# A change to a kernel

A Trainium2 kernel in raw Bass. Each change is traced through the code before it is run; then its result is given, and at the end why.

## The inputs

From the reference program:

~~~python
D_MODEL = 1024
BATCH = 1
SEQ = 2048
DEPTH = 1
DEC_BATCH = 8
DEC_SEQ = 4
PAST_LEN = 16384
PAGE_SIZE = 128
W_A = D_MODEL // 2
HGRN_EXPAND = 128
H_A = W_A // HGRN_EXPAND
DK = HGRN_EXPAND
DV = W_A // H_A
CHUNK = 32
W_B = D_MODEL // 2
POOL_WINDOWS = (2, 4, 8, 16)
N_POOL_GROUPS = len(POOL_WINDOWS)
G_B = W_B // N_POOL_GROUPS
POOL_BUF = max(POOL_WINDOWS) - 1
D_IN = 4 * W_A + 2 * W_B + 2 * D_MODEL
EPS = 1e-6
kernel_name = 'hgrn2_pool_gated_hybrid_step'
_drawn_inputs = setup_inputs
def setup_inputs(seed: int = 0) -> dict:
    key = jax.random.key(seed)
    ks = jax.random.split(key, 14)
    nrm = lambda k, s: jax.random.normal(k, s, jnp.float32)
    return {
        'x_prompt': nrm(ks[0], (BATCH, SEQ, D_MODEL)),
        'x_sample': nrm(ks[1], (DEC_BATCH, DEC_SEQ, D_MODEL)),
        'state_hgrn': 0.5 * nrm(ks[2], (DEPTH, DEC_BATCH, H_A, DK, DV)),
        'state_pool': nrm(ks[3], (DEPTH, DEC_BATCH, POOL_BUF, W_B)),
        'norm_g': 1.0 + 0.02 * nrm(ks[4], (DEPTH, D_MODEL)),
        'w_in': nrm(ks[5], (DEPTH, D_MODEL, D_IN)) * D_MODEL ** -0.5,
        'lb_logits': 0.1 * nrm(ks[6], (DEPTH + 1, W_A)),
        'hgrn_norm_g': 1.0 + 0.02 * nrm(ks[7], (DEPTH, DV)),
        'w_proj_a': nrm(ks[8], (DEPTH, W_A, D_MODEL)) * W_A ** -0.5,
        'w_pool': nrm(ks[9], (DEPTH, N_POOL_GROUPS, G_B, G_B)) * G_B ** -0.5,
        'pool_scale': 1.0 + 0.1 * nrm(ks[10], (DEPTH, W_B)),
        'w_proj_b': nrm(ks[11], (DEPTH, W_B, D_MODEL)) * W_B ** -0.5,
        'w_out': nrm(ks[12], (DEPTH, D_MODEL, D_MODEL)) * D_MODEL ** -0.5,
        'final_norm_g': 1.0 + 0.02 * nrm(ks[13], (D_MODEL,)),
    }
def setup_inputs(seed=0):
    import zlib
    import numpy as np
    out = dict(_drawn_inputs(seed))
    spreads = {}
    factors = {}
    for name, (base, spread) in spreads.items():
        noise = np.random.default_rng([zlib.crc32(name.encode()), seed]).standard_normal(out[name].shape)
        drawn = base * np.exp(spread * noise) if base else spread * noise
        out[name] = __import__('jax').numpy.asarray(drawn.astype(out[name].dtype))
    for name, factor in factors.items():
        out[name] = (out[name] * factor).astype(out[name].dtype)
    return out
~~~

## The kernel

This version passes the check below. Parts that the changes do not touch are left out, as marked.

~~~python
from contextlib import ExitStack
import numpy as np
import concourse.bass as bass
from concourse import mybir
F32 = mybir.dt.float32
F32R = mybir.dt.float32r
U32 = mybir.dt.uint32
ALU = mybir.AluOpType
ACT = mybir.ActivationFunctionType
P = 128
D = 1024
KD = D // P
# ... lines 13 to 15 left out
T = 416
TILES = (SEQ + SAMPLE) // T
H = 4
G = 4
CHUNK = 32
NG = 3
PT = T - SAMPLE
BUF = 15
WINDOWS = (2, 4, 8, 16)
EPS = 1e-6
QSCALE = float(P) ** -0.5
RAW = 2
# ... lines 28 to 34 stand in the diff
UNITS += [("ma", 0), ("mb", 0)]
for _j in range(1, KD):
    UNITS += [("ma", _j), ("mb", _j), ("y", _j - 1)]
UNITS += [("y", KD - 1)]
UNITS += [("out", _j) for _j in range(KD)]
NU = len(UNITS)
# ... lines 41 to 46 left out
NZ = 4
# ... lines 48 to 55 left out
for _s in range(NU):
# ... lines 57 to 67 left out
C_N = 29
# ... lines 69 to 77 left out
TAIL = [slice(0, T // 2), slice(T // 2, T)]
RC_FIRST = G + 1
YNORM = 4
SPLIT_SOONER = [4 * _h + 5 for _h in range(H)]
OUTPUT_SLOT = (5, 6, 7, 9)
def step_kernel(nc, xT, w_all, consts, w_pool, s_in, buf_in, yT, sp_out, pp_out, ss_out, ps_out):
    with ExitStack() as ctx:
        start = (int(nc.sbuf_base) + 63) // 64 * 64
        top = [start]
        def put(name, shape, dt=F32, at=None, parts=P):
            size = 4 * int(np.prod(shape))
            if at is None:
                at = top[0]
                top[0] += (size + 31) // 32 * 32
            return nc.alloc_sbuf_tensor_at(name, [parts, *shape], dt, offset=at)
        def region(size):
            at = top[0]
            top[0] += (size + 31) // 32 * 32
            return at
        B = 4 * T
        BS = (B + 255) // 256 * 256
# ... lines 99 to 106 stand in the diff
        hlo = [put(f"hlo{k}", [T], F32R, h_at + (KD + k) * BS) for k in range(KD)]
        pads = [h_at + k * BS + B for k in range(2 * KD)]
        def pad(name, shape):
            assert 4 * int(np.prod(shape)) <= BS - B
            return put(name, shape, F32, pads.pop())
        y_at = region(2 * KD * BS)
        yhi = [put(f"yhi{k}", [T], F32R, y_at + k * BS) for k in range(KD)]
        ylo = [put(f"ylo{k}", [T], F32R, y_at + (KD + k) * BS) for k in range(KD)]
        begin_at(160)
        r1 = region(16 * B)
        mhi = [put(f"mhi{k}", [T], F32R, r1 + k * B) for k in range(KD)]
        mlo = [put(f"mlo{k}", [T], F32R, r1 + (KD + k) * B) for k in range(KD)]
        r2 = region(KD * B)
        xin = put("xin", [KD, T], F32, r2)
        own = region(2 * B)
# ... lines 122 to 136 left out
        r3 = region(10 * B + 128)
# ... lines 138 to 143 left out
        bg_own = region(B)
# ... lines 145 to 152 left out
        xsq_at = region(2 * B)
        xsq = [put(f"xsq{i}", [T], F32, xsq_at + i * B) for i in range(2)]
        xacc_at = region(B)
        xacc = put("xacc", [T], F32, xacc_at)
        sqh_at = region(B)
# ... lines 158 to 161 left out
        xr_at = region(KD * B)
        xres = put("xres", [KD, T], F32, xr_at)
        s0 = [put(f"s0_{i}", [NB, P], F32, at) for i, at in enumerate((r3 + 4 * 4 * P, y_at + (KD + 5) * BS))]
        snew = [put(f"snew{i}", [NB, P], F32, at) for i, at in enumerate((r3 + 4 * B, xr_at + 4 * NB * P))]
        ktm_at = region(4 * 4 * P)
        ktm = put("ktm", [4, P], F32, ktm_at)
        ks = put("ks", [P], F32R, ktm_at + 3 * 4 * P)
        so_at = [r3 + 7 * B, xr_at + 2 * 4 * NB * P]
        so = [put(f"so{i}", [2, P], F32, at) for i, at in enumerate(so_at)]
        vs = [put(f"vs{i}", [P], F32R, at + 2 * 4 * P) for i, at in enumerate(so_at)]
        vtm = put("vtm", [4, P])
# ... lines 173 to 179 stand in the diff
        kj4 = put("kj4", [NG, 4, CHUNK])
        q4 = [put(f"q4_{i}", [NG, 4, CHUNK]) for i in range(2)]
        wph, wplo = put("wph", [G, P], F32R, kj_at), put("wplo", [G, P], F32R, kj_at + 4 * G * P)
        assert kj_at + 8 * G * P <= top[0]
        pooled_hi = [put(f"pooled_hi{i}", [T], F32R, hg[names.index(n)]) for i, n in enumerate(("e1", "e2"))]
        pooled_lo = [put(f"pooled_lo{i}", [T], F32R, hg[names.index(n)]) for i, n in enumerate(("e4", "e30"))]
# ... lines 186 to 200 left out
        cst = pad("cst", [C_N])
# ... lines 202 to 214 left out
        assert top[0] <= nc.sbuf_usable_end, (top[0], nc.sbuf_usable_end)
        lb0, oml, noml = lb[:, 0], lb[:, 1], lb[:, 2]
        Z = [ctx.enter_context(nc.psum_tensor(f"Z{i}", [P, 512], F32)) for i in range(NZ)]
        B4, B5, B6, B7 = [ctx.enter_context(nc.psum_tensor(f"B{i}", [P, 512], F32)) for i in range(4, 8)]
        k_mem = nc.dram_tensor("k_blocks", (T, P), F32, kind="Internal").ap()
        v_mem = nc.dram_tensor("v_blocks", (T, P), F32, kind="Internal").ap()
# ... lines 221 to 227 stand in the diff
        s0_landed, buf_landed = [sem(f"s0_landed{i}") for i in range(2)], sem("buf_landed")
        y_stored, snew_stored, ends_stored = sem("y_stored"), sem("snew_stored"), sem("ends_stored")
        acc_done, tk_done, sc_done = sem("acc_done"), sem("tk_done"), sem("sc_done")
        p_done, o_done, ssq_done, mix_done = sem("p_done"), sem("o_done"), sem("ssq_done"), sem("mix_done")
        xssq_done, yssq_done = sem("xssq_done"), sem("yssq_done")
        whi_made, sq_made, sg_made, sb_made = sem("whi_made"), sem("sq_made"), sem("sg_made"), sem("sb_made")
        logf_made, exp_made, osq_made, rst_made = sem("logf_made"), sem("exp_made"), sem("osq_made"), sem("rst_made")
        xsq_made, xrs_made, hhi_made = sem("xsq_made"), sem("xrs_made"), sem("hhi_made")
        yhi_made, mhi_made, ysq_made, yrs_made = sem("yhi_made"), sem("mhi_made"), sem("ysq_made"), sem("yrs_made")
        lbe_made = sem("lbe_made")
        wlo_made, kin_made, b_made, d_made = sem("wlo_made"), sem("kin_made"), sem("b_made"), sem("d_made")
        q_made, s_made, s0_copied, og_made = sem("q_made"), sem("s_made"), sem("s0_copied"), sem("og_made")
        t1_made, ylo_made, rc_used, pooled_made = sem("t1_made"), sem("ylo_made"), sem("rc_used"), sem("pooled_made")
        hist_kept, ybm_made, mlo_made = sem("hist_kept"), sem("ybm_made"), sem("mlo_made")
        h32_made, hlo_made, y_made, vms_made = sem("h32_made"), sem("hlo_made"), sem("y_made"), sem("vms_made")
        lb_made, zeroed, ptmp_made = sem("lb_made"), sem("zeroed"), sem("ptmp_made")
        wph_made, wplo_made, pmh_made, pml_made = sem("wph_made"), sem("wplo_made"), sem("pmh_made"), sem("pml_made")
        x0_summed, scaled, tail_read = sem("x0_summed"), sem("scaled"), sem("tail_read")
        kj_made, dq_made = sem("kj_made"), sem("dq_made")
        kt_made, k_kept, ktm_landed = sem("kt_made"), sem("k_kept"), sem("ktm_landed")
        v_scaled, v_kept, vtm_landed = sem("v_scaled"), sem("v_kept"), sem("vtm_landed")
        ssplit, xsplit, ysplit = sem("ssplit"), sem("xsplit"), sem("ysplit")
        ssplit_hi, xsplit_hi, ysplit_hi = sem("ssplit_hi"), sem("xsplit_hi"), sem("ysplit_hi")
        k_made, win_made, merged = sem("k_made"), sem("win_made"), sem("merged")
        xacc_made, yacc_made, masks = sem("xacc_made"), sem("yacc_made"), sem("masks")
        smasks, so_done, so_made, kh_made, split_k, split_v = (sem("smasks"), sem("so_done"), sem("so_made"), sem("kh_made"),
                                                               sem("split_k"),
                                                      sem("split_v"))
        tail_made, tail_squared, tail_summed = sem("tail_made"), sem("tail_squared"), sem("tail_summed")
        z_read = [sem(f"z_read{i}") for i in range(NZ)]
        b4_read, b5_read = sem("b4_read"), sem("b5_read")
        def first(t):
            return t == 0
        def rows(g, j):
            r = 3 - j if g == 1 else j
            return slice(r * CHUNK, (r + 1) * CHUNK)
# ... lines 264 to 267 left out
        def z_bank(kind, i):
            return Z[ACC[(kind, i)] % NZ]
        def z_sem(kind, i):
            return z_read[ACC[(kind, i)] % NZ]
        def z_done(t, kind, i):
            return nth(t, NA // NZ, ACC[(kind, i)] // NZ)
        def b4_done(t, use, h):
# ... lines 275 to 289 stand in the diff
            return t * H + h * (3 if last else 1) + i + 1
        def k_value(t, last, h):
            return 32 * t * H + (16 if last else 32) * (h + 1)
        def win_value(t, last, g, level, sample=False):
            before = sum(range(1, g + 1)) * (2 if last else 1)
            return t * 10 + before + (2 * level + sample if last else level) + 1
        def pooled_value(t, last, g):
            return t * G + g + 1
# ... lines 298 to 316 stand in the diff
                        if s == 4 * h + 7:
                            values_out(t, h)
                        if s == 4 * h + 8:
                            keys_out(t, last, h)
                        if s == 4 * h + 9:
                            values_in(t, last, h)
                            keys_in(t, last, h)
                    n = s + RAW
                    if (n < NU or not last) and not (first(t) and n < FIRST):
                        sp.wait_ge(wlo_made, nth(t, NU, s))
                        sp.dma_start(wraw[n % RAW][:], w_all[n % NU]).then_inc(w_landed[n % RAW], 16)
# ... lines 328 to 330 left out
                    if s == 13 and not first(t):
                        y_store(t - 1)
                    if s == 6 and last:
                        sp.wait_ge(ysplit, t)
                        sp.dma_start(s0[0][:], s_in[0]).then_inc(s0_landed[0], 16)
                        sp.wait_ge(acc_done, t * NA)
# ... lines 337 to 352 left out
                if last:
# ... lines 354 to 358 left out
                    for lo, hi in parts:
                        sp.wait_ge(y_made, t * KD + hi)
                        sp.dma_start(yT[t, :, lo:hi, :], xres[:, lo:hi, :]).then_inc(y_stored, 16)
# ... lines 362 to 405 left out
        def _(pe):
            def three(out, parts, k_rhs, first, final):
                (wh, wl), (xh, xl) = parts, k_rhs
                pe.matmul(out, wh, xh, start=first, stop=False)
                pe.matmul(out, wh, xl, start=False, stop=False)
                return pe.matmul(out, wl, xh, start=False, stop=final)
            def small(t, last, s):
                for h in range(H):
# ... lines 414 to 418 left out
                    if s == base + 7:
# ... lines 420 to 430 left out
                        for g in range(NG):
# ... lines 432 to 437 left out
                            for j in (3, 0, 1, 2):
                                c = slice(g * P + j * CHUNK, g * P + (j + 1) * CHUNK)
# ... lines 440 to 444 left out
                    if s == base + 8:
# ... lines 446 to 449 left out
                        elif last:
# ... lines 451 to 455 left out
                        for g in range(NG):
                            mm = pe.matmul(B6[:, g * P:(g + 1) * P], ktm[:, g, :], vtm[:, g, :], start=True, stop=True)
                        if not last:
                            mm = pe.matmul(B6[:, 3 * P:4 * P], ktm[:, 3, :], vtm[:, 3, :], start=True, stop=True)
                        mm.then_inc(p_done, 1)
# ... lines 461 to 469 left out
                if s in MIX_SLOT:
# ... lines 471 to 475 left out
                    elif g == 0:
                        pe.wait_ge(ybm_made, t * G)
                    elif g == 1:
# ... lines 479 to 487 left out
                if s == YNORM and not first(t):
# ... lines 489 to 492 left out
            def sample_states(t, h):
# ... lines 494 to 498 left out
                for b in range(NB):
                    r, j = divmod(b, 4)
                    mm = pe.matmul(B6[j * CHUNK:(j + 1) * CHUNK, r * P:(r + 1) * P], q2[h % 2][:, PT:T],
                                   s0[h % 2][:, b, :], start=True, stop=True)
                mm.then_inc(so_done, 1)
# ... lines 504 to 517 left out
            def sum_squares(bank, what, final=True):
                pe.matmul(bank[:, 0:T], ones_r[:], sqh[:], start=True, stop=False)
                return pe.matmul(bank[:, 0:T], ones_r[:], sql[what][:], start=False, stop=final)
            def outputs(t, last, h):
                pe.wait_ge(b4_read, b4_done(t, "scores", h))
                pe.wait_ge(b5_read, b5_done(t, "o", h) - 1)
                for g in range(3):
                    c = slice(g * P, (g + 1) * P)
# ... lines 526 to 537 left out
                if not last:
                    mm = pe.matmul(B5[:, PT:T], s_all[:, 3, :], q2[h % 2][:, PT:T], start=False, stop=True,
                                   skip_group_check=True)
                if last:
                    pe.wait_ge(smasks, SMASKS)
                    for r in range(2):
                        mm = pe.matmul(B5[:, PT:T], so[h // 2][:, r, :], sel[r][:].rearrange("p b n -> p (b n)"),
                                       start=False, stop=(r == 1), skip_group_check=True)
                mm.then_inc(o_done, 1)
            def product(t, s, acc, blocks):
                opened(t, acc)
                out = Z[ACC[acc] % NZ][:, 0:T]
                for i, (k, hi, lo, ready, value) in enumerate(blocks):
                    if ready is not None:
                        pe.wait_ge(ready, value)
                    mm = part(s, out, k, hi, lo, i == 0, i == len(blocks) - 1)
                mm.then_inc(acc_done, 1)
            def opened(t, acc):
                n = ACC[acc]
                pe.wait_ge(z_read[n % NZ], t * (NA // NZ) + n // NZ)
            def part(s, out, k, hi, lo, first, final):
                c = slice(k * P, (k + 1) * P)
                return three(out, (whi[s % RING][:, c], wlo[s % RING][:, c]), (hi[:], lo[:]), first, final)
            def tile(t, last):
                for s, (kind, i) in enumerate(UNITS):
# ... lines 563 to 573 stand in the diff
                        def ready(k):
                            return (ylo_made, nth(t, 8, Y_ORDER.index(k))) if i == 0 else (None, None)
                        product(t, s, ("ya", i), [(k, yhi[k], ylo[k], *ready(k)) for k in range(4)])
                        product(t, s, ("yb", i), [(k, yhi[k], ylo[k], *ready(k)) for k in range(4, 8)])
                    elif kind == "out" and i < 2:
                        if i == 0:
                            pe.wait_ge(wlo_made, nth(t, NU, s + 1))
                            for u in range(2):
                                opened(t, ("out", u))
                                for k in range(KD - 1):
                                    if u == 0:
                                        pe.wait_ge(mlo_made, nth(t, KD, k))
                                    part(s + u, Z[ACC[("out", u)] % NZ][:, 0:T], k, mhi[k], mlo[k], k == 0, False)
                            pe.wait_ge(mlo_made, nth(t, KD, KD - 1))
                            for u in range(2):
                                part(s + u, Z[ACC[("out", u)] % NZ][:, 0:T], KD - 1, mhi[KD - 1], mlo[KD - 1], False,
                                     True).then_inc(acc_done, 1)
                    elif kind == "out":
                        product(t, s, (kind, i), [(k, mhi[k], mlo[k], None, None) for k in range(KD)])
                    else:
                        product(t, s, (kind, i), [
                            (k, hhi[k], hlo[k], *((hlo_made, nth(t, KD, k)) if s == 0 else (None, None)))
# ... lines 596 to 630 stand in the diff
                    mm = pe.matmul(B4[:, 0:T], ones_r[:].bitcast(F32), h0[i][:], start=(i == 0), stop=(i == 1))
                mm.then_inc(xssq_done, 1)
            pe.wait_ge(zeroed, ZEROED)
            for _ in range(WARM):
                pe.matmul(B5[:, 0:PT], ones_r[:].bitcast(F32), at_sb[:, 0:PT], start=True, stop=True)
            tile(0, False)
            for t in range(1, TILES - 1):
                tile(t, False)
            tile(TILES - 1, True)
        @block.scalar
# ... lines 641 to 647 stand in the diff
                if k >= 3:
                    act.wait_ge(xacc_made, nth(t, KD - 1, k - 3))
                act.activation(xacc[:] if k == 0 else xsq[k % 2][:], xin[:, k, :],
                               ACT.Square).then_inc(xsq_made, 1)
            def x_norm(value, out):
                act.wait_ge(xssq_done, value)
                act.activation(out[:], B4[:, 0:T], ACT.Ln, bias=eps_t[:], scale=1.0 / D).then_inc(b4_read, 1)
            def x_norm_exp(value, b4_value, out):
                act.wait_ge(b4_read, b4_value)
                act.activation(out[:], out[:], ACT.Exp, scale=-0.5).then_inc(xrs_made, 1)
            def h_hi(value, k):
                act.wait_ge(h32_made, (value - 2) * KD + k + 1)
                act.activation(hhi[k][:], h32[k % 2][:], ACT.Copy).then_inc(hhi_made, 1)
            def sigmoid(t, kind, i, out, done):
                if first(t):
                    act.wait_ge(scaled, SCALED.index((kind, i)) + 1)
                else:
                    act.wait_ge(acc_done, acc_ready(t, kind, i))
# ... lines 666 to 678 left out
            def high_rows(out, src, second):
                act.activation(out[0:SAMPLE], src, ACT.Copy)
                return act.activation(out[second * SAMPLE:(second + 1) * SAMPLE], src, ACT.Copy)
            def head_norm(t, h):
                act.wait_ge(ssq_done, nth(t, H, h))
                act.activation(rst[:], B4[:, 0:T], ACT.Ln, bias=eps_t[:], scale=1.0 / P).then_inc(b4_read, 1)
                act.wait_ge(b4_read, b4_done(t, "ssq", h))
# ... lines 686 to 692 stand in the diff
                        y_square(t - 1, KD - 1)
                    for h in range(H):
                        if s == 4 * h + 1:
                            sigmoid(t, "f", h, sf[h % 2], z_sem("f", h))
                        if s == 4 * h + 2:
                            sigmoid(t, "q", h, qf[h % 2], sq_made)
                        if s == 4 * h + 4:
                            sigmoid(t, "g", h, ga[h % 3], sg_made)
                        if s == 4 * h + 7 and last:
# ... lines 702 to 704 left out
                            act.activation(so[h // 2][:], B6[:, 0:2 * P].rearrange("p (r v) -> p r v", v=P),
                                           ACT.Copy).then_inc(so_made, 1)
# ... lines 707 to 713 left out
                    if s % 4 == 0 and 4 <= s <= 24:
# ... lines 715 to 719 left out
                        if s == 4 and not first(t):
                            y_norm(t - 1)
                    for h in range(H):
                        if s == 4 * h + 9:
                            act.wait_ge(t1_made, t * H + h)
                            act.activation(o_sb[:], B5[:, 0:T], ACT.Copy).then_inc(b5_read, 1)
                    for g in range(G):
                        if s == 17 + 2 * g and not first(t):
                            act.wait_ge(acc_done, acc_ready(t, "u", g))
                            act.wait_ge(hist_kept, t * G)
                            z = z_bank("u", g)
                            if last:
                                act.activation(ext[:, g, BUF:BUF + PT], z[:, 0:PT], ACT.Copy)
                                act.activation(exts[:, g, :, BUF:BUF + NT],
                                               z[:, PT:T].rearrange("p (b n) -> p b n", n=NT),
                                               ACT.Copy).then_inc(z_sem("u", g), 1)
                            else:
                                act.activation(ext[:, g, BUF:EXT], z[:, 0:T], ACT.Copy).then_inc(z_sem("u", g), 1)
# ... lines 738 to 741 left out
                    if s == 20:
                        if first(t):
                            act.wait_ge(wpl_landed, 16)
                        act.wait_ge(sc_done, nth(t, H, H - 1))
                        act.activation(wph[:], wpl[:], ACT.Copy).then_inc(wph_made, 1)
                    if s in MEANS_SPLIT:
# ... lines 748 to 753 left out
                        act.activation(pooled_hi[g % 2][:], pooled[g % 2][:], ACT.Copy).then_inc(pmh_made, 1)
                    for h in range(H):
                        if s == 4 * h + 13:
                            act.wait_ge(og_made, nth(t, H, h))
                            act.activation(yhi[h][:], og[h % 2][:], ACT.Copy).then_inc(yhi_made, 1)
                    if s in MIX_SLOT:
                        g = MIX_SLOT[s]
                        act.wait_ge(ybm_made, nth(t, G, g))
                        act.activation(yhi[4 + g][:], bg[g % 3][:], ACT.Copy).then_inc(yhi_made, 1)
# ... lines 763 to 773 left out
                    if kind == "y":
                        act.wait_ge(merged, nth(t, KD, j))
                        act.activation(mhi[j][:], mA[j % 2][:], ACT.Copy).then_inc(mhi_made, 1)
# ... lines 777 to 780 left out
                if last:
# ... lines 782 to 787 left out
                    for i, (bank, c) in enumerate(zip((B5, B6), TAIL)):
                        act.wait_ge(tail_summed, i + 1)
                        act.activation(yrs[:, c], bank[:, c], ACT.Ln, bias=eps_t[:], scale=1.0 / D).then_inc(tail_read, 1)
# ... lines 791 to 794 left out
            def y_norm(t):
                act.wait_ge(yssq_done, t + 1)
                act.activation(yrs[:], B5[:, 0:T], ACT.Ln, bias=eps_t[:], scale=1.0 / D).then_inc(b5_read, 1)
                act.wait_ge(b5_read, b5_done(t, "yssq", 0))
                act.activation(yrs[:], yrs[:], ACT.Exp, scale=-0.5).then_inc(yrs_made, 1)
            def y_square(t, j):
                act.wait_ge(z_sem("out", j), z_done(t, "out", j))
# ... lines 802 to 807 stand in the diff
            def weighted_hi(k):
                act.wait_ge(x0_landed[k // 2], 16)
                act.activation(hhi[k][:], xin[:, k, :], ACT.Copy,
# ... lines 811 to 835 stand in the diff
            tile(0, False)
            for t in range(1, TILES - 1):
                tile(t, False)
            tile(TILES - 1, True)
        @block.vector
# ... lines 841 to 847 stand in the diff
                dve.wait_ge(v_kept, 64 * (t * H + h))
                z = z_bank("i", h)
                v, zv = [a[:, 0:PT].rearrange("p (g j n) -> p g j n", g=NG, n=CHUNK) for a in (vt, z)]
                dve.transpose(v[:, 0:NG:2], zv[:, 0:NG:2])
                dve.transpose(v[:, 1, ::-1], zv[:, 1])
                dve.transpose(vt[:, PT:T], z[:, PT:T]).then_inc(z_sem("i", h), 1)
            def h_block(value, k):
                if k == 0:
                    dve.wait_ge(xrs_made, value)
                if 2 <= k < KD:
                    dve.wait_ge(hlo_made, (value - 1) * KD + k - 1)
                if k < KD:
                    dve.scalar_tensor_tensor(out=h32[k % 2][:], in0=xin[:, k, :],
                                             scalar=cst[:, C_NG + k:C_NG + k + 1], in1=xrs[:], op0=ALU.mult,
                                             op1=ALU.mult).then_inc(h32_made, 1)
                if k:
                    dve.wait_ge(hhi_made, (value - 1) * KD + k)
                    dve.tensor_tensor(hlo[k - 1][:], h32[(k - 1) % 2][:], hhi[k - 1][:].bitcast(F32),
                                      ALU.subtract).then_inc(hlo_made, 1)
            def gated(t, kind, i, out, made, scalar):
                dve.wait_ge(made, nth(t, 4, i))
                dve.scalar_tensor_tensor(out=out[:], in0=z_bank(kind, i)[:, 0:T], scalar=scalar, in1=out[:],
                                         op0=ALU.mult, op1=ALU.mult).then_inc(z_sem(kind, i), 1)
            def sums(t, last, h):
                dve.wait_ge(logf_made, nth(t, H, h))
                parts = [(0, PT, CHUNK, smask[:, 0:PT]), (PT, T, NT, smask_s[:])] if last else [(0, T, CHUNK, smask[:])]
                for lo, hi, n, mask in parts:
                    ins = dve.tensor_tensor_scan(bc[:, lo:hi], mask, logf[:, lo:hi], 0.0, ALU.mult, ALU.add)
                ins.then_inc(b_made, 1)
                dve.wait_ge(b_made, nth(t, H, h))
                for out, at, sign in ((dd, 0, 1), (dl, 1, -1)):
                    for lo, hi, n, _ in parts:
                        v = bc[:, lo:hi].rearrange("p (c n) -> p c n", n=n)
                        m = n // 2 if at == 0 else n - 1
                        r = v[:, :, m:m + 1].broadcast_to([P, (hi - lo) // n, n])
                        o = out[:, lo:hi].rearrange("p (c n) -> p c n", n=n)
                        a, b = (v, r) if sign == 1 else (r, v)
                        ins = dve.tensor_tensor(o, a, b, ALU.subtract)
# ... lines 886 to 900 left out
            def keys(t, last, h):
# ... lines 902 to 907 left out
                end = dec[:, :, DK + 3:DK - 1:-1]
                decayed(kj4[:, 0:NG:2], k2[:, 0:NG:2], end[:, 0:NG:2])
                decayed(kj4[:, 1, ::-1], k2[:, 1], end[:, 1])
# ... lines 911 to 951 left out
            def low_rows(out, src, place):
                return dve.tensor_tensor(out[place * SAMPLE:(place + 1) * SAMPLE], src, out[0:SAMPLE].bitcast(F32),
                                         ALU.subtract)
# ... lines 955 to 979 left out
            def means(t, last, g):
# ... lines 981 to 989 left out
                dve.scalar_tensor_tensor(out=pooled[g % 2][:, BUF:n], in0=src[:, 2 * BUF:BUF + n], scalar=1.0 / w,
                                         in1=ext[:, g, 2 * BUF:BUF + n], op0=ALU.mult, op1=ALU.subtract)
                if last:
                    dve.scalar_tensor_tensor(
                        out=pooled[g % 2][:, PT:T].rearrange("p (b n) -> p b n", n=NT), in0=srcs[:, :, BUF:BUF + NT],
                        scalar=1.0 / w, in1=exts[:, g, :, BUF:BUF + NT], op0=ALU.mult, op1=ALU.subtract)
                dve.wait_ge(ptmp_made, nth(t, G, g))
                dve.tensor_tensor(pooled[g % 2][:, 0:BUF], ptmp[:], ext[:, g, BUF:2 * BUF],
                                  ALU.subtract).then_inc(pooled_made, 1)
# ... lines 999 to 1001 left out
            def merge(t, j):
                for acc, gate, out, n in (("ya", gA, mA, 0), ("yb", gB, mB, 1)):
                    dve.wait_ge(acc_done, acc_ready(t, acc, j))
# ... lines 1005 to 1007 left out
            def merged_rest(t, j):
                dve.wait_ge(mhi_made, nth(t, KD, j))
                dve.tensor_tensor(mlo[j][:], mA[j % 2][:], mhi[j][:].bitcast(F32), ALU.subtract).then_inc(mlo_made, 1)
            def residual(t, j):
                if j == 0:
                    dve.wait_ge(xres_landed, 16 * t + 16)
                dve.wait_ge(acc_done, acc_ready(t, "out", j))
                dve.tensor_tensor(xres[:, j, :], z_bank("out", j)[:, 0:T], xres[:, j, :],
                                  ALU.add).then_inc(z_sem("out", j), 1)
            def tile(t, last):
                for s in range(NU):
                    kind, j = UNITS[s - 1] if s else (None, 0)
                    if kind == "y":
                        merge(t, j)
                    if first(t) and s:
                        scale(*UNITS[s - 1])
# ... lines 1024 to 1030 stand in the diff
                    if s == 9 and first(t):
                        counts()
                    if s == 50 and first(t):
                        for v in vms:
                            dve.memset(v[:].bitcast(F32), 0.0)
                    if s == YNORM - 2 and not first(t):
# ... lines 1037 to 1043 left out
                    if s in MEANS_SPLIT and s > 19:
                        g = MEANS_SPLIT[s]
                        dve.wait_ge(pmh_made, nth(t, G, g))
                        dve.tensor_tensor(pooled_lo[g % 2][:], pooled[g % 2][:], pooled_hi[g % 2][:].bitcast(F32),
                                          ALU.subtract).then_inc(pml_made, 1)
                    if s % 4 == 2 and 10 <= s <= 22:
# ... lines 1050 to 1053 left out
                        elif not first(t):
# ... lines 1055 to 1060 left out
                    for h in range(H):
# ... lines 1062 to 1067 left out
                        if s == 4 * h + 4:
                            gated(t, "g", h, ga[h % 3], sg_made, cst[:, C_GN:C_GN + 1])
# ... lines 1070 to 1075 left out
                            split(t, s + 1 + AHEAD)
# ... lines 1077 to 1089 left out
                        if s == 4 * h + 3 and not first(t):
# ... lines 1091 to 1107 left out
                        if s == 4 * h + 13:
                            dve.wait_ge(yhi_made, nth(t, 8, Y_ORDER.index(h)))
                            dve.tensor_tensor(ylo[h][:], og[h % 2][:], yhi[h][:].bitcast(F32),
                                              ALU.subtract).then_inc(ylo_made, 1)
                    if s in (20, 24):
                        head_gate(t, s // 4 - 3)
                    for g in range(G):
                        if s == 18 + 2 * g:
                            gated(t, "b", g, bg[g % 3], sb_made, cst[:, C_PS + g:C_PS + g + 1])
                        if s == 18 + 2 * g:
                            means(t, last, g)
                    if s == 19:
                        g = 0
                        dve.wait_ge(pmh_made, nth(t, G, g))
                        dve.tensor_tensor(pooled_lo[g % 2][:], pooled[g % 2][:], pooled_hi[g % 2][:].bitcast(F32),
                                          ALU.subtract).then_inc(pml_made, 1)
                    if s == 20:
                        dve.wait_ge(wph_made, t + 1)
                        dve.tensor_tensor(wplo[:], wpl[:], wph[:].bitcast(F32), ALU.subtract).then_inc(wplo_made, 1)
                    if s in MIX_SLOT:
                        g = MIX_SLOT[s]
                        dve.wait_ge(yhi_made, nth(t, 8, Y_ORDER.index(4 + g)))
                        dve.tensor_tensor(ylo[4 + g][:], bg[g % 3][:], yhi[4 + g][:].bitcast(F32),
                                          ALU.subtract).then_inc(ylo_made, 1)
                    if s in OUTPUT_SLOT and not first(t):
# ... lines 1133 to 1146 left out
                if last:
                    y_split(t, True)
                    dve.wait_ge(acc_done, acc_ready(t, "out", KD - 1))
# ... lines 1150 to 1160 left out
            def split_squares(src, what, made, value):
                dve.tensor_copy(sqh[:], src[:]).then_inc(made[0], 1)
                dve.wait_ge(made[0], value)
                dve.tensor_tensor(sql[what][:], src[:], sqh[:].bitcast(F32), ALU.subtract).then_inc(made[1], 1)
            def output(t, blocks):
                dve.wait_ge(yrs_made, t + 1)
                for j in blocks:
                    dve.scalar_tensor_tensor(out=xres[:, j, :], in0=xres[:, j, :],
                                             scalar=cst[:, C_FG + j:C_FG + j + 1], in1=yrs[:], op0=ALU.mult,
# ... lines 1170 to 1176 left out
            l0, l1 = cst[:, C_LB:C_LB + H], cst[:, C_LB + H:C_LB + 2 * H]
            dve.wait_ge(cst_landed, 16)
            dve.tensor_tensor(lb[:, 5], l0, l1, ALU.max).then_inc(lb_made, 1)
            dve.wait_ge(lb_made, 1)
            dve.tensor_tensor(lb[:, 3], l0, lb[:, 5], ALU.subtract).then_inc(lb_made, 1)
            dve.tensor_tensor(lb[:, 4], l1, lb[:, 5], ALU.subtract).then_inc(lb_made, 1)
            def weighted_lo(k):
                dve.wait_ge(hhi_made, k + 1)
                dve.scalar_tensor_tensor(out=hlo[k][:], in0=xin[:, k, :], scalar=cst[:, C_NG + k:C_NG + k + 1],
                                         in1=hhi[k][:].bitcast(F32), op0=ALU.mult,
                                         op1=ALU.subtract).then_inc(hlo_made, 1)
            def scale(kind, i):
# ... lines 1189 to 1191 left out
                dve.wait_ge(acc_done, acc_ready(0, kind, i))
# ... lines 1193 to 1196 left out
                elif kind == "u":
# ... lines 1198 to 1207 left out
                dve.wait_ge(lb_made, 6)
                dve.tensor_scalar(lb[:, 1], lb[:, 0], -1.0, 1.0, ALU.mult, ALU.add).then_inc(lb_made, 1)
                dve.wait_ge(lb_made, 7)
                dve.tensor_scalar(lb[:, 2], lb[:, 1], -1.0, None, ALU.mult).then_inc(lb_made, 1)
            def counts():
                for g in range(G):
# ... lines 1214 to 1237 stand in the diff
            tile(0, False)
            for t in range(1, TILES - 1):
                tile(t, False)
            tile(TILES - 1, True)
        @block.gpsimd
        def _(pool):
# ... lines 1244 to 1258 left out
            def wins(level):
                return lambda lo, hi: (pa, pb)[level % 2][:, lo:hi]
            def windows(t, last, g):
# ... lines 1262 to 1266 left out
                for level in range(g + 1):
# ... lines 1268 to 1271 left out
                    first = 2 * w - 1
                    if level == 0:
                        a = ext[:, g, first:BUF + n]
                        b = ext[:, g, first - w:BUF + n - w]
                    else:
                        src = wins(level - 1)
                        a, b = src(first, BUF + n), src(first - w, BUF + n - w)
                    pool.tensor_tensor(wins(level)(first, BUF + n), a, b, ALU.add).then_inc(win_made, 1)
                    if last:
                        e = BUF + NT
                        if level == 0:
                            a, b = exts[:, g, :, first:e], exts[:, g, :, first - w:e - w]
                        else:
                            ss = (pas, pbs)[(level - 1) % 2]
                            a, b = ss[:, :, first:e], ss[:, :, first - w:e - w]
                        pool.tensor_tensor((pas, pbs)[level % 2][:, :, first:e], a, b, ALU.add).then_inc(win_made, 1)
            def tile(t, last):
                for s in range(NU):
                    if s == 0 and not first(t):
# ... lines 1291 to 1303 left out
            for value, m in ((1.0, ones[:]), (0.0, ident[:]), (1.0, cmask[:]), (1.0, cmask_s[:]), (1.0, bmask[:]),
                             (1.0, smask[:]), (1.0, smask_s[:]), (0.0, fset[:])):
                step(pool.memset(m, value))
# ... lines 1307 to 1351 left out
def kernel(x_prompt, x_sample, state_hgrn, state_pool, norm_g, w_in, lb_logits, hgrn_norm_g, w_proj_a, w_pool,
# ... lines 1353 to 1359 left out
    x = np.concatenate([xp.reshape(SEQ, D), xs.reshape(SAMPLE, D)]).reshape(TILES, T, KD, P).transpose(0, 3, 2, 1)
    width = D // 2
    first = {"q": 0, "f": width, "i": 2 * width, "g": 3 * width, "u": 4 * width, "b": 5 * width,
             "ma": 6 * width, "mb": 6 * width + D}
    blocks = []
    for kind, i in UNITS:
        if kind == "y":
            blocks.append(np.concatenate([column_block(wa, i * P), column_block(wb, i * P)], axis=1))
        elif kind == "out":
            blocks.append(column_block(wo, i * P))
        else:
            blocks.append(column_block(win, first[kind] + i * P))
    consts = np.concatenate([ng.reshape(KD, P).T, hn.reshape(1, P).T, psc.reshape(G, P).T, fg.reshape(KD, P).T,
                             lbl.reshape(2, H, P).transpose(2, 0, 1).reshape(P, 2 * H)], axis=1)
    arrays = {
        "xT": x, "w_all": np.stack(blocks), "consts": consts, "w_pool": wp[0].transpose(1, 0, 2),
# ... lines 1376 to 1386 left out
    y = np.asarray(r["yT"]).transpose(0, 3, 2, 1).reshape(SEQ + SAMPLE, D)
    return (
        np.ascontiguousarray(y[:SEQ]).reshape(1, SEQ, D),
        np.ascontiguousarray(y[SEQ:]).reshape(NB, NT, D),
# ... lines 1391 to 1395 left out
~~~

## The check

Each version is built for the chip and then run in the instruction-level simulator with its race detector on. The run must end, and the outputs must be finite and agree with the reference within bounds. A version can fail by a data race, a semaphore race, a deadlock, NaN or inf, wrong values, a read of memory that it has not written, or a refusal by the build. The simulator fills memory that was never written with NaN and refuses most reads of bytes that still belong to an earlier tile. The race detector takes semaphore waits and drains, with what follows from them, as order. Queue order serves between TensorE's matmuls and transposes, except in the row-tile case below; on another engine it does not order a compute instruction's write after an earlier compute instruction's read, whatever the distance. It also counts as data races, when nothing orders them, two engines on one PSUM bank and 32-partition quadrant, reads included; two matmuls from different row tiles of one tiling mode into one bank and quadrant; and two Pool instructions in which different Q7 cores both read or both write the same 16 partitions, the cores being counted from each operand's start partition. A wait on an engine's compute instruction covers its earlier compute instructions. Most reads of SBUF or PSUM bytes last written under another tensor's name are refused, padding included.

## Change 1, to the kernel above

~~~diff
--- before.py
+++ after.py
@@ -28,7 +28,7 @@
 RING = 4
 AHEAD = RING - 1
 EARLY = 4
-WARM = 4
+WARM = 2
 FIRST = EARLY + 2
 UNITS = [(kind, h) for h in range(H) for kind in "fqig"]
 UNITS += [(kind, g) for g in range(G) for kind in "ub"]
@@ -99,8 +99,10 @@
         def begin_at(offset):
             top[0] += (offset - top[0]) % 256
         wraw = [put(f"wraw{i}", [D]) for i in range(RAW)]
-        whi = [put(f"whi{i}", [D], F32R) for i in range(RING)]
-        wlo = [put(f"wlo{i}", [D], F32R) for i in range(RING)]
+        w_at = region(2 * RING * 4 * D)
+        whi4, wlo4 = put("whi4", [RING, D], F32R, w_at), put("wlo4", [RING, D], F32R, w_at + 4 * RING * D)
+        whi = [put(f"whi{i}", [D], F32R, w_at + 4 * D * i) for i in range(RING)]
+        wlo = [put(f"wlo{i}", [D], F32R, w_at + 4 * D * (RING + i)) for i in range(RING)]
         begin_at(64)
         h_at = region(2 * KD * BS)
         hhi = [put(f"hhi{k}", [T], F32R, h_at + k * BS) for k in range(KD)]
@@ -173,7 +175,7 @@
         vms_at = region(2 * 4 * 4 * P)
         vms = [put(f"vms{i}", [4, P], F32R, vms_at + 4 * 4 * P * i) for i in range(2)]
         xrs0 = put("xrs0", [T], F32, vms_at)
-        wraw0 = [put(f"wraw0_{i}", [D], F32, xr_at + 4 * D * i) for i in range(EARLY - RAW)]
+        wraw4 = put("wraw4", [EARLY, D], F32, y_at)
         kj_at = top[0]
         qr0 = put("qr0", [NG, 3, CHUNK])
         qr1 = put("qr1", [NG, 2, CHUNK])
@@ -221,7 +223,8 @@
         def sem(name):
             return ctx.enter_context(nc.semaphore(name))
         w_landed = [sem(f"w_landed{i}") for i in range(RAW)]
-        w0_landed = [sem(f"w0_landed{i}") for i in range(EARLY - RAW)]
+        w4_landed = [sem(f"w4_landed{i}") for i in range(5)]
+        w4_hi_made, w4_lo_made = sem("w4_hi_made"), sem("w4_lo_made")
         x0_landed = [sem(f"x0_landed{i}") for i in range(4)]
         xin_landed, xres_landed, cst_landed = sem("xin_landed"), sem("xres_landed"), sem("cst_landed")
         wpl_landed = sem("wpl_landed")
@@ -275,15 +278,12 @@
             return nth(t, len(B4_USES), B4_USES.index((use, h))) + 1
         def b5_done(t, use, h):
             return nth(t, len(B5_USES), B5_USES.index((use, h)))
-        def raw(t, n):
-            return wraw0[n - RAW] if first(t) and RAW <= n < EARLY else wraw[n % RAW]
+        def raw(n):
+            return wraw[n % RAW]
         def raw_landed(engine, t, n):
-            if first(t) and n < RAW:
-                engine.wait_ge(w_landed[n], 16)
-            elif first(t) and n < EARLY:
-                engine.wait_ge(w0_landed[n - RAW], 16)
-            else:
-                engine.wait_ge(w_landed[n % RAW], 16 * (t * (NU // RAW) + n // RAW))
+            engine.wait_ge(w_landed[n % RAW], 16 * (t * (NU // RAW) + n // RAW - 1))
+        def pair(i):
+            return slice(2 * i * P, 2 * (i + 1) * P)
         def s_value(t, last, h, i):
             return t * 4 * H + h * (NG + NB if last else 4) + i + 1
         def p_value(t, last, h, i):
@@ -298,19 +298,14 @@
         block = ctx.enter_context(nc.Block())
         @block.sync
         def _(sp):
+            units = w_all[0:EARLY].rearrange("u p d -> p u d")
             for i in range(4):
                 sp.dma_start(xin[:, 2 * i:2 * i + 2, :], xT[0, :, 2 * i:2 * i + 2, :]).then_inc(x0_landed[i], 16)
-                if i == 0:
-                    sp.dma_start(cst[:], consts).then_inc(cst_landed, 16)
-                if i == 0:
-                    sp.dma_start(wraw[0][:], w_all[0]).then_inc(w_landed[0], 16)
-            sp.dma_start(wraw[1][:], w_all[1]).then_inc(w_landed[1], 16)
-            for n in range(RAW, EARLY):
-                sp.dma_start(wraw0[n - RAW][:], w_all[n]).then_inc(w0_landed[n - RAW], 16)
+                u = 0 if i else 1
+                sp.dma_start(wraw4[:, u:EARLY, pair(i)], units[:, u:EARLY, pair(i)]).then_inc(w4_landed[i + 1], 16)
+            for n in range(EARLY, FIRST):
+                sp.dma_start(wraw[n % RAW][:], w_all[n]).then_inc(w_landed[n % RAW], 16)
             sp.dma_start(wpl[:], w_pool).then_inc(wpl_landed, 16)
-            for n in range(EARLY, FIRST):
-                sp.wait_ge(wlo_made, n - EARLY + 1)
-                sp.dma_start(wraw[n % RAW][:], w_all[n]).then_inc(w_landed[n % RAW], 16)
             def tile(t, last):
                 for s in range(NU):
                     for h in range(H):
@@ -563,11 +558,9 @@
                     if first(t) and s == 6:
                         pe.wait_ge(masks, MASKS)
                     small(t, last, s)
-                    if first(t) and s < 3:
+                    if first(t) and s < EARLY:
                         if s == 0:
-                            first_unit()
-                        else:
-                            late_low(s)
+                            first_units()
                         continue
                     pe.wait_ge(wlo_made, nth(t, NU, s))
                     if kind == "y":
@@ -596,35 +589,34 @@
                             for k in range(KD)])
                 if last:
                     y_squares(t, True)
-            def first_unit():
-                out = Z[0][:, 0:T]
-                pe.wait_ge(whi_made, 1)
-                for k in range(KD):
+            def high(u, kk):
+                for k in kk:
                     c = slice(k * P, (k + 1) * P)
                     pe.wait_ge(hhi_made, k + 1)
-                    pe.matmul(out, whi[0][:, c], hhi[k][:], start=(k == 0), stop=False)
+                    pe.matmul(Z[u][:, 0:T], whi[u][:, c], hhi[k][:], start=(k == 0), stop=False)
                     pe.wait_ge(hlo_made, k + 1)
-                    pe.matmul(out, whi[0][:, c], hlo[k][:], start=False, stop=False)
-                    if k:
-                        first_low(out, k - 1, False)
-                first_low(out, KD - 1, True).then_inc(acc_done, 1)
-            def late_low(u):
-                out = Z[u][:, 0:T]
-                pe.wait_ge(whi_made, u + 1)
-                for k in range(KD):
-                    if u == 2 and k == 3:
-                        x_squares()
+                    pe.matmul(Z[u][:, 0:T], whi[u][:, c], hlo[k][:], start=False, stop=False)
+            def low(u, kk):
+                for k in kk:
                     c = slice(k * P, (k + 1) * P)
-                    pe.matmul(out, whi[u][:, c], hhi[k][:], start=(k == 0), stop=False)
-                    pe.matmul(out, whi[u][:, c], hlo[k][:], start=False, stop=False)
-                pe.wait_ge(wlo_made, u + 1)
-                for k in range(KD):
-                    mm = pe.matmul(out, wlo[u][:, k * P:(k + 1) * P], hhi[k][:], start=False, stop=(k == KD - 1))
-                mm.then_inc(acc_done, 1)
-            def first_low(out, k, final):
-                if k == 0:
-                    pe.wait_ge(wlo_made, 1)
-                return pe.matmul(out, wlo[0][:, k * P:(k + 1) * P], hhi[k][:], start=False, stop=final)
+                    mm = pe.matmul(Z[u][:, 0:T], wlo[u][:, c], hhi[k][:], start=False, stop=(k == KD - 1))
+                return mm
+            def first_units():
+                for i in range(3):
+                    kk = (2 * i, 2 * i + 1)
+                    for u in range(EARLY):
+                        pe.wait_ge(w4_hi_made, i + 2 if i or u else 1)
+                        high(u, kk)
+                    pe.wait_ge(w4_lo_made, i + 1)
+                    for u in range(EARLY):
+                        low(u, kk)
+                x_squares()
+                kk = (KD - 2, KD - 1)
+                for u in range(EARLY):
+                    pe.wait_ge(whi_made, EARLY)
+                    high(u, kk)
+                    pe.wait_ge(wlo_made, EARLY)
+                    low(u, kk).then_inc(acc_done, 1)
             def x_squares():
                 for i in range(2):
                     pe.wait_ge(x0_summed, KD - 3 + i)
@@ -641,7 +633,7 @@
         def _(act):
             def split(t, n):
                 raw_landed(act, t, n)
-                act.activation(whi[n % RING][:], raw(t, n)[:], ACT.Copy).then_inc(whi_made, 1)
+                act.activation(whi[n % RING][:], raw(n)[:], ACT.Copy).then_inc(whi_made, 1)
             def x_square(t, k):
                 if k == 0:
                     act.wait_ge(xin_landed, 16 * t + 16)
@@ -686,7 +678,7 @@
                 act.activation(rst[:], rst[:], ACT.Exp, scale=-0.5).then_inc(rst_made, 1)
             def tile(t, last):
                 for s in range(NU):
-                    if (s + AHEAD < NU or not last) and not (first(t) and s + AHEAD < FIRST):
+                    if (s + AHEAD < NU or not last) and not (first(t) and s + AHEAD < EARLY):
                         act.wait_ge(acc_done, t * NA + (LAST_ACC[s - 1] + 1 if s else 0))
                         split(t, s + AHEAD)
                     if s == 0 and not first(t):
@@ -802,6 +794,8 @@
                 if j >= 3:
                     act.wait_ge(yacc_made, nth(t, KD - 1, j - 3))
                 act.activation(yacc[:] if j == 0 else ysq[j % 2][:], xres[:, j, :], ACT.Square).then_inc(ysq_made, 1)
+            act.dma_start(cst[:], consts).then_inc(cst_landed, 16)
+            act.dma_start(wraw4[:, 0, pair(0)], w_all[0, :, pair(0)]).then_inc(w4_landed[0], 16)
             act.preload_act_table_set(LN_EXP)
             act.wait_ge(zeroed, ZEROED)
             act.wait_ge(cst_landed, 16)
@@ -811,25 +805,26 @@
                                scale=cst[:, C_NG + k:C_NG + k + 1]).then_inc(hhi_made, 1)
             def square(k):
                 act.activation(h0[k][:], xin[:, k, :], ACT.Square).then_inc(xsq_made, 1)
+            def units_hi(i, first, end, landed, made, n):
+                act.wait_ge(w4_landed[landed], 16)
+                act.activation(whi4[:, first:end, pair(i)], wraw4[:, first:end, pair(i)], ACT.Copy).then_inc(made, n)
+            units_hi(0, 0, 1, 0, w4_hi_made, 1)
             weighted_hi(0)
             weighted_hi(1)
+            units_hi(0, 1, EARLY, 1, w4_hi_made, 1)
             square(0)
-            split(0, 0)
-            weighted_hi(2)
-            weighted_hi(3)
-            for k in range(4, KD):
-                weighted_hi(k)
-            split(0, 1)
             square(1)
-            split(0, 2)
-            for k in range(2, KD):
-                square(k)
+            for i in range(1, 4):
+                weighted_hi(2 * i)
+                weighted_hi(2 * i + 1)
+                if i < 3:
+                    units_hi(i, 0, EARLY, i + 1, w4_hi_made, 1)
+                else:
+                    units_hi(i, 0, EARLY, i + 1, whi_made, EARLY)
+                square(2 * i)
+                square(2 * i + 1)
             act.wait_ge(lb_made, 3)
             act.activation(lb[:, 3:5], lb[:, 3:5], ACT.Exp).then_inc(lbe_made, 1)
-            for n in range(3, FIRST):
-                if n >= RING:
-                    act.wait_ge(acc_done, n - RING + 1)
-                split(0, n)
             x_norm(1, xrs0)
             x_norm_exp(1, 1, xrs0)
             act.wait_ge(lb_made, LB_STEPS)
@@ -841,7 +836,7 @@
         def _(dve):
             def split(t, n):
                 dve.wait_ge(whi_made, nth(t, NU, n))
-                dve.tensor_tensor(wlo[n % RING][:], raw(t, n)[:], whi[n % RING][:].bitcast(F32),
+                dve.tensor_tensor(wlo[n % RING][:], raw(n)[:], whi[n % RING][:].bitcast(F32),
                                   ALU.subtract).then_inc(wlo_made, 1)
             def values(t, h):
                 dve.wait_ge(acc_done, acc_ready(t, "i", h))
@@ -1024,7 +1019,7 @@
                     for h in range(H):
                         if s == 4 * h + 7:
                             scores(t, last, h)
-                    if (s + AHEAD < NU or not last) and not (first(t) and s + AHEAD < FIRST) and s not in SPLIT_SOONER:
+                    if (s + AHEAD < NU or not last) and not (first(t) and s + AHEAD < EARLY) and s not in SPLIT_SOONER:
                         split(t, s + AHEAD)
                     if s == 0 and not first(t):
                         residual(t - 1, KD - 1)
@@ -1214,24 +1209,26 @@
                     dve.tensor_scalar(rc[:, g, :], rc[:, g, :], float(WINDOWS[g]), None, ALU.min).then_inc(rc_used, 1)
                 dve.wait_ge(rc_used, G)
                 dve.reciprocal(rc[:], rc[:]).then_inc(rc_used, 1)
-            weighted_lo(0)
-            weighted_lo(1)
-            split(0, 0)
-            weighted_lo(2)
-            weighted_lo(3)
-            for k in range(4, KD):
-                weighted_lo(k)
-            split(0, 1)
-            split(0, 2)
-            for k in range(2, KD):
+            def units_lo(i, hi, value, made, n):
+                dve.wait_ge(hi, value)
+                dve.tensor_tensor(wlo4[:, 0:EARLY, pair(i)], wraw4[:, :, pair(i)],
+                                  whi4[:, 0:EARLY, pair(i)].bitcast(F32), ALU.subtract).then_inc(made, n)
+            def squares_sum(k):
                 dve.wait_ge(xsq_made, k + 1)
                 if k > 3:
                     dve.wait_ge(x0_summed, k - 3)
                 dve.tensor_tensor(h0[k % 2][:], h0[k % 2][:], h0[k][:], ALU.add).then_inc(x0_summed, 1)
-            split(0, 3)
+            for i in range(4):
+                weighted_lo(2 * i)
+                weighted_lo(2 * i + 1)
+                if i < 3:
+                    units_lo(i, w4_hi_made, i + 2, w4_lo_made, 1)
+                else:
+                    units_lo(i, whi_made, EARLY, wlo_made, EARLY)
+                if i:
+                    squares_sum(2 * i)
+                    squares_sum(2 * i + 1)
             bounds()
-            split(0, 4)
-            split(0, 5)
             dve.wait_ge(masks, MASKS)
             dve.wait_ge(xrs_made, 1)
             dve.wait_ge(lb_made, LB_STEPS)
~~~

### Trace

1. The diff, hunk by hunk.
- `WARM` goes from 4 to 2: fewer warm-up matmuls into `B5`.
- `whi`/`wlo` move into the region `w_at`. The new names `whi4` and `wlo4` cover the same bytes.
- `wraw0` (at `xr_at`) is replaced by `wraw4`, shape `[EARLY, D]`, at `y_at`.
- `w0_landed` is replaced by `w4_landed[0..4]`, `w4_hi_made` and `w4_lo_made`.
- `raw` loses `t`. `raw_landed` waits for `16 * (t * (NU // RAW) + n // RAW - 1)`. `pair(i)` is a slice of 256 columns.
- Sync start: `wraw4` is loaded in column pairs, and units 4 and 5 go into `wraw` without a wait. The `cst` load leaves this queue.
- PE: slots 0 to 3 of tile 0 become `first_units()`, on `Z[0..3]`, with `x_squares()` on `B4`.
- ScalarE: `split` in tile 0 now runs from unit 4. Two DMAs are added. `units_hi` writes `whi4`, and the squares are interleaved.
- VectorE: `split` runs from unit 4. `units_lo` writes `wlo4`, and `squares_sum` is interleaved.

2. Space. The region is `2 * 4 * 4 * 1024` = 32768 bytes, the same as eight tensors of 4096 bytes before. `wraw4` allocates nothing new. With B = 1664 and BS = 1792, the region `y_at` holds 16 × 1792 = 28672 bytes, and `wraw4` takes 16384 of them.

3. Counts on `w_landed`. NU = 16 + 8 + 2 + 21 + 1 + 8 = 56, so NU // RAW = 28. Before the change, units 2 and 3 bypassed `wraw`. Unit 0 gave 16, unit 4 gave 32, and the old formula `16 * (n // 2)` gave 32 for n = 4, which agrees. After the change the first load on slot 0 is unit 4, giving 16, and the formula gives 16 × (2 − 1) = 16. Unit 5 on slot 1 also gives 16. Unit 6 is issued at s = 4 after `wlo_made` reaches `nth(0, NU, 4)` = 5. It gives 32, and the formula gives 16 × 2 = 32. Unit 55 needs 16 × 26, and the odd loads 5 to 55 number 26. For n = 56 at t = 0 the wait is 16 × 27, and the even loads 4 to 56 number 27. Each refill waits until the previous load on its slot has been consumed, so only one DMA is in flight per semaphore.

4. Counts on the split semaphores. `w4_hi_made` steps to 1 (unit 0, pair 0), 2 (units 1 to 3, pair 0), 3 (pair 1) and 4 (pair 2). PE waits `i + 2 if i or u else 1`, which is 1 for (0,0), 2 for (0,u>0), 3 for i = 1 and 4 for i = 2. `units_lo` waits 2, 3, 4. `w4_lo_made` steps 1, 2, 3, and PE waits `i + 1`. The last pair raises `whi_made` and `wlo_made` by 4 at once, so both stand at 4, and `split(0, 4)` brings them to 5 = `nth(0, NU, 4)`. Whether the builder accepts a compute increment of 4, the Trainium skill does not say beyond its line that compute semaphores go by 1. Whether tile 0 still holds waits on `whi_made` or `wlo_made` below 4 depends on omitted lines.

5. Is there a cycle at the start? `x_squares()` now comes before the last pair and waits `x0_summed` 5 and 6. Those come from `squares_sum(6)` and `squares_sum(7)`, which need `xsq_made` 7 and 8. ScalarE issues those squares after `units_hi(3, ...)`, which waits only on DMAs. None of the printed start-up instructions on ScalarE or VectorE before that point waits on PE. `acc_done` reaches 1 to 4 in the order of u, as before. No cycle shows.

6. Ring reuse. At s = 1 ScalarE waits `acc_done` ≥ `LAST_ACC[0] + 1` and writes `whi[0]`. PE's reads of `whi[0]` end with `high(0, kk)`, just before `low(0, kk)`, which carries the first `acc_done`. VectorE's read of `whi4` in `units_lo(3)` is covered as well, because PE waited on `wlo_made` ≥ 4 before that `low`. VectorE's write of `wlo[0]` follows `whi_made` ≥ 5 and inherits the same order. This reuse is ordered.

7. PSUM. The four groups are open at once, but each has its own tensor `Z[u]` of 512 fp32 values, one bank each. `start=(k == 0)` is set only on the first matmul of each group, and with one bank each no group clears another's bits. `B4` is a fifth bank.

8. Who writes the bytes of `whi[0]`, under that name, before the first read? The printed writers are these:
- `units_hi`: `act.activation(whi4[:, first:end, pair(i)], ...)`, under the name `whi4`.
- `split`: `act.activation(whi[n % RING][:], ...)`, under the names `whi0` to `whi3`.

The start-up calls `split(0, 0)` to `split(0, 5)` are removed. The calls in the tile need `s + AHEAD >= EARLY`, so the first is n = 4 at s = 1, after `acc_done` ≥ 1.

The first read is `high(0, (0, 1))`: `pe.matmul(Z[u][:, 0:T], whi[u][:, c], hhi[k][:], ...)` with u = 0 and k = 0. It reads bytes `w_at` to `w_at` + 512 through the tensor `whi0`. Those bytes were last written by `units_hi(0, 0, 1, ...)` through `whi4`, row 0, columns 0 to 255, which is `w_at` to `w_at` + 1024. The addresses agree, and the wait on `w4_hi_made` ≥ 1 orders the two. The names differ: `put("whi4", ...)` and `put(f"whi{i}", ...)` are separate allocations at one offset. The check refuses most reads of bytes last written under another tensor's name. This read meets that rule on every schedule, at the first real matmul after the warm-up.

9. The same pattern holds for `wlo`. `units_lo` writes `wlo4`, and `low` reads `wlo[u][:, c]` under `wlo0` to `wlo3`. It would be refused later in the same way. The reads inside `units_lo` stay within their names: `wraw4` was written by DMA as `wraw4`, and `whi4` by ScalarE as `whi4`.

10. `wraw4` over `y_at`. It covers `yhi[0..7]` (0 to 14336), `ylo[0]` and the start of `ylo[1]` (16128 to 16384). The first printed write of `yhi[0]` is at s = 13, long after `wlo_made` ≥ 4, and ScalarE's `acc_done` waits carry that order. `s0[1]` also lies in this region, at `y_at + (KD + 5) * BS`, past the end of `wraw4`; other tensors placed in it may stand in omitted lines. The DMA patterns are three-dimensional with the partition first and 256 contiguous elements, issued from the sync and scalar queues without a cast. That is legal.

11. Squares. `square(k)` has no wait of its own. It follows `weighted_hi(k)`, which waited `x0_landed[k // 2]` on the same engine. `squares_sum(2)` waits `xsq_made` ≥ 3, which covers `h0[0]` and `h0[2]`. `squares_sum(4)` waits `x0_summed` ≥ 1 for its own earlier write of `h0[0]`. Where `h0` is placed is left out.

12. Weighing. The semaphore counts, the ring reuse and the banks close on printed lines. The increment by 4 is an open point at build time or in the race detector, but nothing printed shows a refusal, and the printed waits that meet it ask for exactly 4. The read of `whi[0]` over bytes written as `whi4` is certain and comes at the first weight matmul, ahead of the jump to 4 at run time. The forecast is a refused read of bytes that belong to another tensor.

Verdict before the run: it reads memory that it has not written, or goes out of bounds (chance of passing: 8 in 100).

### Result

The version read memory that it had not written, or went out of bounds.

~~~text
RuntimeError: Attempt to read data for sbuf tensor whi0_53 (id: 10) accessed memory that's potentially conflicting with
  - whi4_51 (line 92, 
~~~

## Trying a fix

Step 8 found this: `whi0_53` is the tensor read, and `whi4_51`, from line 92, is the conflicting tensor; the message is cut after that. Step 9 names the same slip for `wlo`. The repair can give both widths of access one tensor each.

~~~diff
--- before.py
+++ after.py
@@ -102,6 +102,6 @@
         w_at = region(2 * RING * 4 * D)
         whi4, wlo4 = put("whi4", [RING, D], F32R, w_at), put("wlo4", [RING, D], F32R, w_at + 4 * RING * D)
-        whi = [put(f"whi{i}", [D], F32R, w_at + 4 * D * i) for i in range(RING)]
-        wlo = [put(f"wlo{i}", [D], F32R, w_at + 4 * D * (RING + i)) for i in range(RING)]
+        whi = [whi4[:, i] for i in range(RING)]
+        wlo = [wlo4[:, i] for i in range(RING)]
         begin_at(64)
         h_at = region(2 * KD * BS)
~~~

Rows of `whi4` and `wlo4` have the old offsets and shape, so `split`, `part`, `high` and `low` keep their bytes while every access carries one tensor name. The list entries become access patterns that are sliced again, as `units` already is. Space and counts stay unchanged. The risks are the increments by 4 and left-out tensors that may share `wraw4`'s region, which the early stop could have hidden. A pass is more likely than not. Chance of passing: 77 in 100.

The patched version passed the check.

The run bears out the double naming as the fault: with `whi` and `wlo` as slices of `whi4` and `wlo4`, the check passes, increments by 4 included. Bytes, instructions and waits are the same as before, so the patch only quiets the check; the patched version was not run on a chip. It gives up no overlap and no part of the change. The `wlo` line was not tested alone. Indexing `whi4` and `wlo4` directly in `high` and `low` is another place to mend, but that was not run.

## Why change 1 failed

The rule comes from the check: most reads of bytes last written under another tensor's name are refused, and a matmul's read of its weights is here. In the earlier passing kernel the same reads of `whi[0]` were protected by `split(0, 0)`, which wrote under the name that was read. By the code the addresses agreed and the semaphore wait ordered write and read, so only the checker objects here (chip not run).

The trace in hindsight. Step 8 decided it. One detail of step 10 is false: the ScalarE load into `wraw4[:, 0, pair(0)]` has two dimensions, not three, which does not touch the verdict. The second fault of step 9, `wlo4` read as `wlo0` to `wlo3`, was not reached in the first run; the patched version removes it in the same edit. The doubt of step 4 about `then_inc(made, n)` with n = `EARLY` is settled for the build and simulator: those lines stand unchanged in the patched version, which also has no deadlock or race from left-out waits. Steps 4, 10 and 11 left points to omitted lines, and steps 3 and 6 took `nth` and `LAST_ACC` from left-out definitions.

To carry over. When a change adds a second allocation over bytes that already have a tensor name, check that every read of those bytes goes through the name that last wrote them. Slices of one tensor share its name; separate allocations at one offset do not.
